# A change to a kernel

A Trainium2 kernel in Tile. Each change is traced through the code before it is run; then its result is given, and at the end why.

## The inputs

From the reference program:

~~~python
D_MODEL = 2048
BATCH = 1
SEQ = 256
DEPTH = 1
CHUNK = 64
Q_BLOCK = 128
ATT_HEADS = 4
ATT_HEAD_DIM = 128
ATT_V_DIM = 2 * ATT_HEAD_DIM
ATT_WIDTH = ATT_HEADS * ATT_V_DIM
ROPE_THETA = 10000.0
CONV_CH = D_MODEL - ATT_WIDTH
CONV_WIDTH = 31
QK_COLS = ATT_HEADS * 2 * ATT_HEAD_DIM
IN_COLS = 2 * QK_COLS + ATT_WIDTH + 2 * CONV_CH
MIX_WIDTH = ATT_WIDTH + CONV_CH
FFN_HIDDEN = int(math.ceil(8 * D_MODEL / 3 / 256) * 256)
EPS = 1e-6
LN_EPS = 1e-5
kernel_name = "hybrid_diffattn_conformerconv_block"
_drawn_inputs = setup_inputs
def setup_inputs(seed: int = 0) -> dict:
    key = jax.random.key(seed)
    ks = jax.random.split(key, 20)
    f32 = jnp.float32
    L = DEPTH
    d = ATT_HEAD_DIM
    nrm = lambda k, shape, s: jax.random.normal(k, shape, f32) * s
    return {
        "x": jax.random.normal(ks[0], (BATCH, SEQ, D_MODEL), f32),
        "norm1_g": 1.0 + nrm(ks[1], (L, D_MODEL), 0.02),
        "w_in": nrm(ks[2], (L, D_MODEL, IN_COLS), D_MODEL ** -0.5),
        "q_norm_g": 1.0 + nrm(ks[3], (L, d), 0.02),
        "k_norm_g": 1.0 + nrm(ks[4], (L, d), 0.02),
        "lambda_q1": nrm(ks[5], (L, d), 0.1),
        "lambda_k1": nrm(ks[6], (L, d), 0.1),
        "lambda_q2": nrm(ks[7], (L, d), 0.1),
        "lambda_k2": nrm(ks[8], (L, d), 0.1),
        "subln_g": 1.0 + nrm(ks[9], (L, ATT_V_DIM), 0.02),
        "conv_w": nrm(ks[10], (L, CONV_WIDTH, 1, CONV_CH), CONV_WIDTH ** -0.5),
        "conv_b": nrm(ks[11], (L, CONV_CH), 0.02),
        "conv_ln_g": 1.0 + nrm(ks[12], (L, CONV_CH), 0.02),
        "conv_ln_b": nrm(ks[13], (L, CONV_CH), 0.02),
        "w_out": nrm(ks[14], (L, MIX_WIDTH, D_MODEL), MIX_WIDTH ** -0.5),
        "norm2_g": 1.0 + nrm(ks[15], (L, D_MODEL), 0.02),
        "w_gate": nrm(ks[16], (L, D_MODEL, FFN_HIDDEN), D_MODEL ** -0.5),
        "w_up": nrm(ks[17], (L, D_MODEL, FFN_HIDDEN), D_MODEL ** -0.5),
        "w_down": nrm(ks[18], (L, FFN_HIDDEN, D_MODEL), FFN_HIDDEN ** -0.5),
    }
def setup_inputs(seed=0):
    import zlib
    import numpy as np
    out = dict(_drawn_inputs(seed))
    spreads = {}
    factors = {'norm1_g': 2.857,
     'q_norm_g': 5.88,
     'k_norm_g': 5.66,
     'lambda_k2': 3.823,
     'subln_g': 5.333,
     'conv_b': 3.369,
     'conv_ln_g': 6.362,
     'conv_ln_b': 7.004,
     'norm2_g': 4.373}
    for name, (base, spread) in spreads.items():
        noise = np.random.default_rng([zlib.crc32(name.encode()), seed]).standard_normal(out[name].shape)
        drawn = base * np.exp(spread * noise) if base else spread * noise
        out[name] = __import__('jax').numpy.asarray(drawn.astype(out[name].dtype))
    for name, factor in factors.items():
        out[name] = (out[name] * factor).astype(out[name].dtype)
    return out
~~~

## The kernel

This version passes the check below. Parts that the changes do not touch are left out, as marked.

~~~python
import math
from collections import deque
from contextlib import ExitStack
import numpy as np
import concourse.bass as bass
import concourse.tile as tile
from concourse import mybir
from concourse.masks import make_identity
from concourse._compat import with_exitstack
F32 = mybir.dt.float32
F32R = mybir.dt.float32r
AF = mybir.ActivationFunctionType
ALU = mybir.AluOpType
AX = mybir.AxisListType
P = 128
D = 2048
S = 256
NM = S // P
CHUNK = 64
H = 4
DH = 128
E = 2 * DH
CC = 1024
NCT = CC // P
W = 31
FF = 5632
KD = D // P
N = 512
LINE = 128
EPS = 1e-6
LN_EPS = 1e-5
LAMBDA_INIT = 0.8 - 0.6 * math.exp(0.0)
THETA = 10000.0
MASKED = -3.0e38
ROWS = (("norm1_g", "g1", KD), ("norm2_g", "g2", KD), ("subln_g", "sg", 2),
        ("conv_b", "cb", NCT), ("conv_ln_g", "lg", NCT), ("conv_ln_b", "lb", NCT))
VECS = ("q_norm_g", "k_norm_g", "lambda_q1", "lambda_k1", "lambda_q2", "lambda_k2")
NR = sum(n for _, _, n in ROWS)
AT = {key: sum(n for _, _, n in ROWS[:i]) for i, (_, key, _) in enumerate(ROWS)}
NK = 2
WARM = (14, 5)
XPARTS = (range(0, 2), range(2, 4), range(4, 8), range(8, 12), range(12, 16))
CONV_BLOCKS = (1, 1, 2, 2, 2)
AHEAD = 2
RAW_BUFS = 4
AUX = 4
LAG = (3, 2, 6)
HL_BUFS = 3
KTILE_US = 1.30
TAP_US = 0.396
CHAIN_US = 0.127
LO_US = 0.568
FGROUPS = (4, 4, 3)
HK = KD // 2
NS = 4
REST = [k for k in range(KD) if k % HK >= NS]
TWOS = [tuple(REST[i : i + 2]) for i in range(0, len(REST), 2)]
BY_DMA = TWOS[-1:]
ORDER = "sggsggsuusuu"
FIRST = "gugusgsusgsu"
Q1, Q6, Q7, Q5, Q2, Q4, Q3, QX = range(8)
PRODUCTS = ((Q1, 0, 5), (Q6, 5, 1), (Q7, 6, 2), (Q5, 4, 3), (Q2, 1, 6), (Q4, 3, 0), (Q3, 2, 4))
HI_AHEAD, LO_AHEAD = 3, 2
TO_TRANSPOSE = 5
def rope_constants():
    inv = np.float32(THETA) ** (-np.arange(0, DH, 2, dtype=np.float32) / np.float32(DH))
    ang = np.arange(S, dtype=np.float32)[:, None] * inv[None, :].astype(np.float32)
    c, s = np.cos(ang), np.sin(ang)
    return np.ascontiguousarray(
        np.stack([np.concatenate([c, c], -1), np.concatenate([-s, s], -1)], 1).astype(np.float32)
    )
@with_exitstack
def tile_block(
    ctx: ExitStack,
    tc: tile.TileContext,
    x, conv_w, gains, vecs, rope, wts, out, placed_at,
):
    nc = tc.nc
    PSUM = bass.MemoryType.PSUM
    act, dve, pool, pe, sp = nc.scalar, nc.vector, nc.gpsimd, nc.tensor, nc.sync
    const = ctx.enter_context(tc.tile_pool(name="const", bufs=1))
    small = ctx.enter_context(tc.tile_pool(name="small", bufs=4))
    lhs = ctx.enter_context(tc.tile_pool(name="lhs", bufs=KD // 2))
    wp = ctx.enter_context(tc.tile_pool(name="wp", bufs=4))
    early = ctx.enter_context(tc.tile_pool(name="early", bufs=2))
    prestack = ExitStack()
    pre = prestack.enter_context(tc.tile_pool(name="pre", bufs=2))
    acc_ps = ctx.enter_context(tc.tile_pool(name="acc", bufs=4, space=PSUM))
    aux_ps = ctx.enter_context(tc.tile_pool(name="aux", bufs=AUX, space=PSUM))
    h = [const.tile([P, D], F32, tag=f"h{m}", name=f"h{m}") for m in range(NM)]
    ident = const.tile([P, P], F32, tag="ident", name="ident")
    make_identity(nc, ident)
    neghalf = const.tile([P, 8], F32, tag="neghalf", name="neghalf")
    pool.memset(neghalf, -0.5)
    def warm_up(n):
        warm = aux_ps.tile([P, N], F32, tag="aux", name="ps_warm")
        for _ in range(n):
            pe.transpose(warm[:, :P], ident, ident)
    warm_up(WARM[0])
    rows = pre.tile([NR, P], F32, tag="rows", name="rows", bufs=1)
    act.dma_start(out=rows, in_=gains)
    act.copy(small.tile([P, 8], F32, tag="rsq", name="first"), neghalf)
    cols = const.tile([P, NR], F32, tag="cols", name="cols")
    def gain_columns():
        ps = aux_ps.tile([P, N], F32, tag="aux", name="ps_cols")
        pe.transpose(ps[:, :NR], rows, ident[:NR, :NR])
        act.copy(cols, ps[:, :NR])
    def col(key, k):
        return cols[:, AT[key] + k : AT[key] + k + 1]
    cw = pre.tile([P, LINE * 2], F32, tag="cw", name="cw", bufs=1)[:, : NCT * W].rearrange("p (c w) -> p c w", c=NCT)
    gcs = {}
    neg_lam = const.tile([P, 1], F32, tag="neg_lam", name="neg_lam")
    cw_rows = [pre.tile([W, N], F32, tag="va", name="cw_rows") for _ in range(CC // N)]
    rt = pre.tile([P, NM, 2, DH], F32, tag="vb", name="rt")
    gb = pre.tile([P, 2, DH], F32, tag="att", name="gb", bufs=4)
    lamv = pre.tile([P, 4, DH], F32, tag="vc", name="lamv")
    def late_loads():
        flat = conv_w.rearrange("o w i c -> (o w i) c")
        for i in range(CC // N):
            sp.dma_start(out=cw_rows[i], in_=flat[:, i * N : (i + 1) * N])
        for t, v in ((gb, vecs[:2]), (lamv, vecs[2:])):
            sp.dma_start(out=t, in_=v.rearrange("(o v) d -> o v d", o=1).to_broadcast(list(t.shape)))
        sp.dma_start(out=rt, in_=rope.rearrange("(m p) c d -> p m c d", p=P))
    def late_constants():
        late_loads()
        yield from lag(4)
        pw = aux_ps.tile([P, N], F32, tag="aux", name="ps_cw")
# ... lines 128 to 136 left out
        for i, key in enumerate("qk"):
            for m in range(NM):
                t = pre.tile([P, 2, DH], F32, tag=f"gcs{key}{m}", name=f"gcs{key}{m}", bufs=1)
# ... lines 140 to 143 left out
        lp = pre.tile([P, 2, DH], F32, tag="att", name="lp", bufs=4)
# ... lines 145 to 148 left out
    ls = const.tile([P, 2], F32, tag="ls", name="ls")
    def negative_lambda():
        le = const.tile([P, 2], F32, tag="le", name="le")
        act.activation(le, ls, AF.Exp)
        pool.tensor_tensor(neg_lam, le[:, 1:2], le[:, 0:1], ALU.subtract)
        pool.tensor_scalar(neg_lam, neg_lam, 1.0, -LAMBDA_INIT, ALU.mult, ALU.add)
    def rsqrt_mean(dst, ss, n, eps):
        k = dst.shape[-1]
        t = small.tile([P, 8], F32, tag="rsq", name="rsq")
        pool.tensor_scalar(t[:, :k], ss, 1.0 / n, eps, ALU.mult, ALU.add)
        pool.tensor_tensor(dst, t[:, :k], neghalf[:, :k], ALU.pow)
    halves = {}
    def lhs_pair(pfx, k):
        if k % 2 == 0:
            halves[pfx] = lhs_two(pfx, k)
        return tuple(t[:, k % 2, :] for t in halves[pfx])
    def lhs_two(pfx, k):
        return tuple(lhs.tile([P, 2, S], F32R, tag=f"l{x}", name=f"{pfx}{x}{k}") for x in ("hi", "lo"))
    def split_scaled(pair, src, scale):
        hi, lo = pair
        act.activation(hi, src, AF.Copy, scale=scale)
        dve.scalar_tensor_tensor(lo, src, scale, hi.bitcast(F32), ALU.mult, ALU.subtract)
    running = []
    def start(gen):
        running.append(gen)
    def resume():
        for g in list(running):
            if next(g, StopIteration) is StopIteration:
                running.remove(g)
    def lag(n):
        for _ in range(n):
            yield
    held = [0]
    def room(n, hold=0):
        while held[0] + n > AUX:
            yield
        held[0] += hold
# ... lines 186 to 188 left out
    def spend(us):
        credit[0] -= us
    def run_side():
        credit[0] = min(credit[0] + KTILE_US, KTILE_US)
        while side and credit[0] > 0:
            side_step()
    def side_step():
        two = side[:2]
        turn[0] += 1
        q = two[turn[0] % len(two)]
        spend(TAP_US if len(two) > 1 else TAP_US + CHAIN_US)
        q.popleft()()
        if not q:
            side.remove(q)
    chunks = []
    before = {}
    def block(w, cols, ks, xs, done=None, bkey=None, first=True, last=True, spare=False, cuts=()):
        ks = list(ks)
        cols = [(cols, N)] if isinstance(cols, int) else cols
        width = sum(n for _, n in cols)
        bkey = bkey if bkey is not None else ("b", len(chunks))
        i = 0
        cuts = list(cuts)
        while i < len(ks):
            part = ks[i : i + (cuts.pop(0) if cuts else NK * N // width)]
            i += len(part)
            chunks.append(dict(w=w, k0=part[0], nk=len(part), cols=cols, width=width, xs=xs, bkey=bkey,
                               first=part[0] == ks[0] and first, last=last and i == len(ks),
                               done=done if i == len(ks) else None, spare=spare, by_dma=False,
                               load=load_chunk, round=round_chunk,
                               split=split_chunk, multiply=multiply))
    next_weight = [0]
    def weights(parts):
        n = sum(w for _, _, _, w in parts)
        src = wts[next_weight[0] : next_weight[0] + P * n].rearrange("(p n) -> p n", n=n)
        placed_at.append((next_weight[0], n, parts))
        next_weight[0] += P * n
        return src
    def load_chunk(c):
        view = lambda t: t.rearrange("p (k n) -> p k n", n=c["width"])[:, : c["nk"]]
        c["view"] = view
        if c.get("spare_raw"):
            c["raw"] = view(early.tile([P, 4 * N], F32, tag="wb", name="raw")[:, : NK * N])
        else:
            c["raw"] = view(wp.tile([P, NK * N], F32, tag="raw", name="raw", bufs=RAW_BUFS))
        ks = c["ks"] if "ks" in c else range(c["k0"], c["k0"] + c["nk"])
        src = weights([(c["w"], k, col, n) for k in ks for col, n in c["cols"]])
        sp.dma_start(out=c["raw"].rearrange("p k n -> p (k n)"), in_=src)
    def round_chunk(c):
        c["hi"] = c["view"](wp.tile([P, NK * N], F32R, tag="whi", name="whi", bufs=HL_BUFS))
        act.copy(c["hi"], c["raw"])
        if c["by_dma"]:
            c["lo"] = c["view"](wp.tile([P, NK * N], F32R, tag="wlo", name="wlo", bufs=HL_BUFS))
            act.activation(c["lo"], c["raw"], AF.Copy, scale=-1.0)
            pool.dma_start(out=c["lo"], in_=c["raw"].bitcast(F32R), accum_op=ALU.add)
    def split_chunk(c):
        if not c["by_dma"]:
            c["lo"] = c["view"](wp.tile([P, NK * N], F32R, tag="wlo", name="wlo", bufs=HL_BUFS))
            dve.tensor_tensor(c["lo"], c["raw"], c["hi"].bitcast(F32), ALU.subtract)
            spend(LO_US * c["nk"] * c["width"] / N)
    def operand(xs, k):
        while (pair := xs(k)) is None:
            while side:
                side_step()
            resume()
        return pair
    accs = {}
    def multiply(c):
        hi, lo = c["hi"], c["lo"]
        key = c["bkey"]
        if c["first"]:
            if c["spare"]:
# ... lines 261 to 263 left out
                accs[key] = [aux_ps.tile([P, N], F32, tag="aux", name="acc") for _ in range(NM)]
            else:
                accs[key] = [acc_ps.tile([P, N], F32, tag="acc", name="acc") for _ in range(NM)]
        width = c["width"]
        ps = [t[:, :width] for t in accs[key]]
        nk = c["nk"]
        def first_half(m, j):
            ms = slice(m * P, (m + 1) * P)
            xhi, xlo = operand(c["xs"], c["k0"] + j)
            pe.matmul(ps[m], xhi[:, ms], hi[:, j, :], start=c["first"] and j == 0, stop=False)
            pe.matmul(ps[m], xlo[:, ms], hi[:, j, :], start=False, stop=False)
        def second_half(m, j):
            ms = slice(m * P, (m + 1) * P)
            xhi, _ = operand(c["xs"], c["k0"] + j)
            pe.matmul(ps[m], xhi[:, ms], lo[:, j, :], start=False, stop=c["last"] and j == nk - 1)
# ... lines 279 to 293 left out
        run_side()
        if c["done"]:
            start(c["done"](ps))
    def run_chunks():
        n = len(chunks)
        i = j = 0
        for t in range(n):
            hi_lead, lo_lead = lead(t)
            while j < min(i, t + 1 + lo_lead):
                chunks[j]["split"](chunks[j])
                j += 1
            while i < min(n, t + 1 + hi_lead):
                if i in before:
                    before[i]()
                chunks[i]["load"](chunks[i])
                chunks[i]["round"](chunks[i])
                i += 1
                if hi_lead == lo_lead:
                    chunks[j]["split"](chunks[j])
                    j += 1
            while j < min(n, t + 1 + lo_lead):
                chunks[j]["split"](chunks[j])
                j += 1
            chunks[t]["multiply"](chunks[t])
            if chunks[t].get("prompt") and chunks[t]["done"]:
                resume()
        while running:
            resume()
    xT = {}
    rstd1 = [const.tile([P, 1], F32, tag=f"rstd1_{m}", name=f"rstd1_{m}") for m in range(NM)]
    ss1 = [small.tile([P, D // N], F32, tag=f"ss1_{m}", name=f"ss1_{m}", bufs=1) for m in range(NM)]
    def square_sum(src, accum, **kw):
        junk = pre.tile([P, N], F32, tag="junk", name="junk", bufs=1)
        act.activation(junk[:, : src.shape[-1]], src, AF.Square, accum_out=accum, **kw)
    def x_load(ks):
        cs = slice(ks[0] * P, (ks[-1] + 1) * P)
        for m in range(NM):
            sp.dma_start(out=h[m][:, cs], in_=x[m * P : (m + 1) * P, cs])
    def x_part(ks):
        for k in ks:
            ps = aux_ps.tile([P, N], F32, tag="aux", name="ps_x")
            for m in range(NM):
                pe.transpose(ps[:, m * P : (m + 1) * P], h[m][:, k * P : (k + 1) * P], ident)
            xT[k] = lhs_pair("x", k)
            split_scaled(xT[k], ps[:, :S], col("g1", k))
    def x_rest():
        c = 0
        for part in XPARTS[1:]:
            x_part(part)
            yield
            yield
            if part[-1] % (N // P) == N // P - 1:
                for m in range(NM):
                    square_sum(h[m][:, c * N : (c + 1) * N], ss1[m][:, c : c + 1])
                c += 1
        for m in range(NM):
            ss = small.tile([P, 1], F32, tag="ss1", name="ss1")
            dve.tensor_reduce(ss, ss1[m], AX.X, ALU.add)
            rsqrt_mean(rstd1[m], ss, D, EPS)
        yield
        normed.append(True)
    normed = []
    NB = N // P
    HN = N // 2
    UP = NB * (S + W - 1)
    upad = [pre.tile([P, -(-UP // LINE) * LINE], F32, tag=f"upad{b}", name=f"upad{b}", bufs=1)[:, :UP].rearrange(
# ... lines 360 to 362 left out
    y = pre.tile([P, NCT, S], F32, tag="y", name="y", bufs=1)
    def glu_done(c0, nct, ps):
# ... lines 365 to 369 left out
        for m in range(NM):
            sig.append(pre.tile([P, HN], F32, tag="p1", name="sig"))
# ... lines 372 to 374 left out
        for m in range(NM):
            u = pre.tile([P, HN], F32, tag="wt", name="u", bufs=4)
# ... lines 377 to 381 left out
        pt = aux_ps.tile([P, 2, S], F32, tag="aux", name="ps_u")
# ... lines 383 to 392 left out
    def tap(k, ct):
        src = upad[ct // NB][:, ct % NB, k : k + S]
        wk = cw[:, ct, k : k + 1]
        dve.scalar_tensor_tensor(y[:, ct, :], src, wk, y[:, ct, :], ALU.mult, ALU.add)
        if k == W - 1:
            tapped[ct // NB] += 1
            if tapped[ct // NB] == NB:
                start(conv_back(ct // NB))
    tapped = [0, 0]
    ytok = {}
    stats = [small.tile([P, 2, dve.BN_STATS_DIM], F32, tag=f"stats{m}", name=f"stats{m}", bufs=1) for m in range(NM)]
    mixc = {}
    mixa = {}
    def conv_back(b):
# ... lines 407 to 409 left out
        for m in range(NM):
            pt = aux_ps.tile([P, N], F32, tag="aux", name="ps_y")
# ... lines 412 to 427 left out
        act.activation(small.tile([P, 8], F32, tag="rsq", name="first"), neghalf, AF.Silu)
        mv = small.tile([P, NM, 2], F32, tag="mv", name="mv")
        for m in range(NM):
            dve.bn_aggr(mv[:, m, :], stats[m].rearrange("p a b -> p (a b)"))
        lnr = small.tile([P, NM], F32, tag="lnr", name="lnr")
        rsqrt_mean(lnr, mv[:, :, 1], 1.0, LN_EPS)
        lnb = small.tile([P, NM], F32, tag="lnb", name="lnb")
# ... lines 435 to 441 left out
        for b in range(2):
            for t in range(NB // 2):
                yield from room(1)
                pt = aux_ps.tile([P, 2, S], F32, tag="aux", name="ps_ln")
# ... lines 446 to 449 left out
                for j in range(2):
                    ct = b * NB + 2 * t + j
                    z = pre.tile([P, S], F32, tag="p1", name="z")
                    act.activation(z, pt[:, j, :], AF.Silu, bias=col("lb", ct), scale=col("lg", ct))
                    hi = pre.tile([P, S], F32R, tag="mchi", name=f"mchi{ct}", bufs=NCT)
                    lo = pre.tile([P, S], F32R, tag="mclo", name=f"mclo{ct}", bufs=NCT)
# ... lines 456 to 460 left out
    v_sb = [pre.tile([P, H * E], F32, tag=f"v{m}", name=f"v{m}", bufs=1) for m in range(NM)]
    qkT = {key: pre.tile([P, 2 * H, S], F32, tag=f"{key}T", name=f"{key}T", bufs=1) for key in "qk"}
# ... lines 463 to 476 left out
    def qk_rows(key, b, m, ps):
        G = N // DH
        spend(1.65)
        ss = small.tile([P, G], F32, tag="ssq", name="ssq")
        for j in range(G):
            square_sum(ps[:, j * DH : (j + 1) * DH], ss[:, j : j + 1], scale=rstd1[m])
        f = small.tile([P, G], F32, tag="fq", name="fq")
# ... lines 484 to 486 left out
        qn = pre.tile([P, G, DH], F32, tag="va", name="qn")
# ... lines 488 to 490 left out
        t1 = pre.tile([P, G, DH], F32, tag="vb", name="t1")
        t2 = pre.tile([P, G, DH], F32, tag="vc", name="t2")
# ... lines 493 to 501 left out
        pt = aux_ps.tile([P, G, P], F32, tag="aux", name="ps_qk")
# ... lines 503 to 507 left out
    def attend_scores(hd):
# ... lines 509 to 511 left out
        for m in range(NM):
            L = (m + 1) * P
            sc = aux_ps.tile([P, 2, S], F32, tag="aux", name="ps_s")
# ... lines 515 to 521 left out
        for m in range(NM):
            L = (m + 1) * P
            sc = scs[m]
            dve.memset(sc[:CHUNK, :, L - CHUNK : L], MASKED)
            nmx = small.tile([P, 2], F32, tag="nmx", name="nmx")
# ... lines 527 to 530 left out
        for m in range(NM):
            L = (m + 1) * P
            pr = pre.tile([P, 2, S], F32, tag="pr", name="pr", bufs=4)
            sm = small.tile([P, 2], F32, tag="sm", name="sm")
# ... lines 535 to 542 left out
        for m in range(NM):
            r = small.tile([P, 2], F32, tag="r", name="r")
            dve.reciprocal(r, sms[m])
            a1 = small.tile([P, 1], F32, tag="a1", name="a1")
# ... lines 547 to 552 left out
        for m in range(NM):
            L = (m + 1) * P
            p1 = pre.tile([P, S], F32, tag="p1", name="p1")
# ... lines 556 to 559 left out
        for m in range(NM):
            L = (m + 1) * P
            wt = pre.tile([P, S], F32, tag="wt", name="wt", bufs=4)
# ... lines 563 to 567 left out
        pt = aux_ps.tile([P, 3, P], F32, tag="aux", name="ps_wt")
# ... lines 569 to 574 left out
    def v_done(b, ps):
        yield
        for m in range(NM):
            act.activation(v_sb[m][:, b * N : (b + 1) * N], ps[m], AF.Copy, scale=rstd1[m])
        yield
        for hd in (2 * b, 2 * b + 1):
            start(attend_values(hd))
            yield
    def attend_values(hd):
        while hd not in wTs:
# ... lines 585 to 588 left out
        o = aux_ps.tile([P, NM, E], F32, tag="aux", name="ps_o")
# ... lines 590 to 594 left out
        ss = small.tile([P, NM], F32, tag="sso", name="sso")
        for m in range(NM):
            square_sum(o[:, m, :], ss[:, m : m + 1])
        r = small.tile([P, NM], F32, tag="ro", name="ro")
        rsqrt_mean(r, ss, E, EPS)
        yield from lag(2)
        for m in range(NM):
            at_ = pre.tile([P, E], F32, tag="att", name="att", bufs=4)
# ... lines 603 to 607 left out
        pt = aux_ps.tile([P, 2, S], F32, tag="aux", name="ps_at")
# ... lines 609 to 611 left out
        for e in range(2):
            mixa[2 * hd + e] = lhs_pair("a", 2 * hd + e) if hd >= 2 else tuple(
                pre.tile([P, S], F32R, tag=t, name=t, bufs=4) for t in ("mahi", "malo"))
            split_scaled(mixa[2 * hd + e], pt[:, e, :], col("sg", e))
        spend(-0.9)
    hT = {}
    hn = []
    ss2 = [const.tile([P, 4], F32, tag=f"ss2_{m}", name=f"ss2_{m}") for m in range(NM)]
    rstd2 = [const.tile([P, 1], F32, tag=f"rstd2_{m}", name=f"rstd2_{m}") for m in range(NM)]
    def out_done(n, ps):
        cs = slice(n * N, (n + 1) * N)
        for m in range(NM):
            dve.tensor_tensor(h[m][:, cs], h[m][:, cs], ps[m], ALU.add)
        if n == 2:
            held[0] -= NM
        yield
        for t in range(0, N // P, 2):
            k = n * (N // P) + t
            yield from room(1)
            pt = aux_ps.tile([P, 2, S], F32, tag="aux", name="ps_h")
            for i in range(2):
                for m in range(NM):
                    pe.transpose(pt[:, i, m * P : (m + 1) * P], h[m][:, (k + i) * P : (k + i + 1) * P], ident)
            if k % HK == 0:
                hn.append(early.tile([P, HK, S], F32, tag="wb", name="hn"))
# ... lines 637 to 647 left out
        if n == D // N - 1:
            yield
            for m in range(NM):
                ss = small.tile([P, 1], F32, tag="ssh", name="ssh")
# ... lines 652 to 656 left out
            ffn["pool"] = ctx.enter_context(tc.tile_pool(name="ffn", bufs=1))
            start(make_forms())
    ffn = {}
    actT = {}
    sil = {}
    def silu_done(ps):
        yield
        for m in range(NM):
            sil[m] = ffn["pool"].tile([P, N], F32, tag=f"sum{m}", name="sil")
            act.activation(sil[m], ps[m], AF.Silu, scale=rstd2[m])
    def up_done(j, ps):
        fp = ffn["pool"]
        yield
        aa = []
        for m in range(NM):
            a = fp.tile([P, N], F32, tag=f"sum{2 + m}", name="a")
            dve.scalar_tensor_tensor(a, ps[m], rstd2[m], sil[m], ALU.mult, ALU.mult)
            aa.append(a)
        yield
        yield from transposed(j, aa)
    def transposed(j, aa):
        for t in range(N // P // 2):
            pool_, tag = (aux_ps, "aux") if j else (acc_ps, "acc")
            pt = pool_.tile([P, 2, S], F32, tag=tag, name="ps_a")
            for i in range(2):
                for m in range(NM):
                    c = (2 * t + i) * P
                    pe.transpose(pt[:, i, m * P : (m + 1) * P], aa[m][:, c : c + P], ident)
            hi, lo = lhs_two("a", j * (N // P) + 2 * t)
            act.copy(hi, pt)
            yield from lag(2)
            dve.tensor_tensor(lo, pt, hi.bitcast(F32), ALU.subtract)
            for i in range(2):
                actT[j * (N // P) + 2 * t + i] = (hi[:, i, :], lo[:, i, :])
            yield from lag(2 if j else 1)
    forms = {}
    def make_forms():
        fp = ffn["pool"]
        rep = fp.tile([P, S], F32, tag="sum1", name="rep")
# ... lines 696 to 698 left out
        ps = aux_ps.tile([P, N], F32, tag="aux", name="ps_r")
        for m in range(NM):
            pe.transpose(ps[:, m * P : (m + 1) * P], rep[:, m * P : (m + 1) * P], ident)
        yield
        rb = fp.tile([P, S], F32, tag="sum2", name="rb")
        act.copy(rb, ps[:, :S])
        yield
        for i in range(2):
            for k in range(0, HK, 4):
                t = hn[i][:, k : k + 4, :]
                dve.tensor_tensor(t, t, rb.unsqueeze(1).to_broadcast([P, 4, S]), ALU.mult)
                yield
        nr = HK - NS
        chi = fp.tile([P, 2 * nr, S], F32R, tag="chi", name="chi")
        clo = fp.tile([P, 2 * nr, S], F32R, tag="clo", name="clo")
        for i in range(2):
            act.copy(chi[:, i * nr : (i + 1) * nr], hn[i][:, NS:])
        yield
        for i in range(2):
            dve.tensor_tensor(clo[:, i * nr : (i + 1) * nr], hn[i][:, NS:],
                              chi[:, i * nr : (i + 1) * nr].bitcast(F32), ALU.subtract)
            yield
        forms.update(plain={k: (chi[:, i, :], clo[:, i, :]) for i, k in enumerate(REST)})
        a11, a21 = (hn[0][:, :NS, m * P : (m + 1) * P] for m in range(NM))
        a12, a22 = (hn[1][:, :NS, m * P : (m + 1) * P] for m in range(NM))
        fhi = fp.tile([P, 7, NS, P], F32R, tag="fhi", name="fhi")
        flo = fp.tile([P, 7, NS, P], F32R, tag="flo", name="flo")
        f = fp.tile([P, 7, NS, P], F32, tag="wh", name="sums", bufs=2)
        dve.scalar_tensor_tensor(f[:, 4], a21, -1.0, a22, ALU.mult, ALU.subtract)
        dve.scalar_tensor_tensor(f[:, 5], f[:, 4], -1.0, a11, ALU.mult, ALU.subtract)
        act.copy(fhi[:, 0], a11)
        act.copy(fhi[:, 1], a12)
        act.activation(fhi[:, 3], a22, AF.Copy, scale=-1.0)
        yield
        dve.tensor_tensor(f[:, 6], a11, a21, ALU.subtract)
        dve.tensor_tensor(f[:, 2], a12, f[:, 5], ALU.subtract)
        act.copy(fhi[:, 4:7], f[:, 4:7])
        act.copy(fhi[:, 2], f[:, 2])
        yield
        for i, a in ((0, a11), (1, a12)):
            dve.tensor_tensor(flo[:, i], a, fhi[:, i].bitcast(F32), ALU.subtract)
        yield
        dve.scalar_tensor_tensor(flo[:, 3], a22, -1.0, fhi[:, 3].bitcast(F32), ALU.mult, ALU.subtract)
        dve.tensor_tensor(flo[:, 2], f[:, 2], fhi[:, 2].bitcast(F32), ALU.subtract)
        yield
        dve.tensor_tensor(flo[:, 4:7], f[:, 4:7], fhi[:, 4:7].bitcast(F32), ALU.subtract)
        forms.update(hi=fhi, lo=flo)
    def load_pair(c):
        c["b"] = early.tile([P, 4, N], F32, tag="wb", name="wb")
        src = weights([(w, k, c["col"], N) for w in ("w_up", "w_gate") for k in (c["k"], c["k"] + HK)])
        sp.dma_start(out=c["b"].rearrange("p k n -> p (k n)"), in_=src)
    def round_pair(c):
        fp = ffn["pool"]
        assert "hi" in forms
        b = c["b"]
        c["t"] = t = fp.tile([P, 4, N], F32, tag="wt", name="wt")
        c["hi"] = fp.tile([P, 7, N], F32R, tag="wh", name="wh", bufs=2)
        dve.tensor_tensor(t[:, 2:4], b[:, 1:3], b[:, 0:1].to_broadcast([P, 2, N]), ALU.subtract)
        dve.tensor_tensor(t[:, 1], b[:, 1], t[:, 3], ALU.add)
        dve.tensor_tensor(t[:, 0], t[:, 1], b[:, 3], ALU.subtract)
        act.copy(c["hi"][:, 4:], b[:, 1:])
        act.copy(c["hi"][:, :4], t)
    def split_pair(c):
        c["lo"] = ffn["pool"].tile([P, 7, N], F32R, tag="wl", name="wl", bufs=2)
        dve.tensor_tensor(c["lo"][:, 4:], c["b"][:, 1:], c["hi"][:, 4:].bitcast(F32), ALU.subtract)
        dve.tensor_tensor(c["lo"][:, :4], c["t"], c["hi"][:, :4].bitcast(F32), ALU.subtract)
    def sum_bank(c, i):
        sums = c["sums"]
        if i not in sums:
            tag, pool_ = ("acc", acc_ps) if i < 4 else ("aux", aux_ps)
            sums[i] = pool_.tile([P, N], F32, tag=tag, name=f"q{i}")
        return sums[i]
    def multiply_pair(c):
        while "hi" not in forms:
            resume()
        fhi, flo, p = forms["hi"], forms["lo"], c["k"]
        for n, (q, f, w) in enumerate(c["products"]):
            ps = sum_bank(c, q)
            first, last = c["first"].get(q), c["last"].get(q)
            pe.matmul(ps, fhi[:, f, p, :], c["hi"][:, w], start=bool(first), stop=False)
            pe.matmul(ps, flo[:, f, p, :], c["hi"][:, w], start=False, stop=False)
            pe.matmul(ps, fhi[:, f, p, :], c["lo"][:, w], start=False, stop=bool(last))
            if n in (1, 3, 5):
                resume()
        resume()
        if c["done"]:
            start(c["done"](c["sums"]))
    def multiply_two(c):
        hi, lo = c["hi"], c["lo"]
        qs = (Q3, QX) if c["kind"] == "u" else (Q2, Q4)
        for i, k in enumerate(c["ks"]):
            x1, x2 = forms["plain"][k]
            for m, q in enumerate(qs):
                ms = slice(m * P, (m + 1) * P)
                ps = sum_bank(c, q)
                pe.matmul(ps, x1[:, ms], hi[:, i, :], start=i == 0 and bool(c["first"].get(q)), stop=False)
                pe.matmul(ps, x2[:, ms], hi[:, i, :], start=False, stop=False)
        resume()
        for m, q in enumerate(qs):
            ms = slice(m * P, (m + 1) * P)
            for i, k in enumerate(c["ks"]):
                pe.matmul(sum_bank(c, q), forms["plain"][k][0][:, ms], lo[:, i, :], start=False,
                          stop=i == 1 and bool(c["last"].get(q)))
        resume()
        if c["done"]:
            start(c["done"](c["sums"]))
    def fast_block(j, order, after_down):
        units, sums = [], {}
        left = dict(s=list(range(NS)), g=list(TWOS), u=list(TWOS))
        for kind in order:
            what = left[kind].pop(0)
            c = dict(kind=kind, sums=sums, done=None, first={}, last={})
            if kind == "s":
                c.update(k=what, col=j * N, load=load_pair, round=round_pair, split=split_pair,
                         multiply=multiply_pair, uses=[q for q, _, _ in PRODUCTS], products=PRODUCTS)
            else:
                c.update(ks=what, w="w_gate" if kind == "g" else "w_up", nk=2, width=N, cols=[(j * N, N)],
                         by_dma=j > 1 and what in BY_DMA,
                         load=load_chunk, round=round_chunk, split=split_chunk, multiply=multiply_two,
                         uses=(Q3, QX) if kind == "u" else (Q2, Q4))
            units.append(c)
        assert not any(left.values())
        if after_down:
            units[0]["products"] = PRODUCTS[4:] + PRODUCTS[:4]
        for q in range(8):
            users = [c for c in units if q in c["uses"]]
            users[0]["first"][q] = users[-1]["last"][q] = True
        [c for c in units if c["kind"] == "s"][-1]["done"] = products_done
        units[-1].update(done=lambda sums: block_done(j, sums), prompt=True)
        chunks.extend(units)
    halfway = {}
    def products_done(q):
        fp = ffn["pool"]
        w1, u2, u3, w4 = (fp.tile([P, N], F32, tag=f"sum{i}", name=f"sum{i}") for i in range(4))
# ... lines 833 to 842 left out
        act.activation(u3, u3, AF.Silu)
        halfway.update(g=(w1, u3), u=(u2, w4))
    def block_done(j, q):
        while "g" not in halfway:
            yield
        g, u = halfway.pop("g"), halfway.pop("u")
        for m, i in enumerate((Q3, QX)):
            dve.tensor_tensor(u[m], q[i], u[m], ALU.add)
        for m in range(NM):
            dve.tensor_tensor(u[m], u[m], g[m], ALU.mult)
        yield from lag(TO_TRANSPOSE)
        yield from transposed(j, u)
    def down_done(g, n, ps):
        cs = slice(n * N, (n + 1) * N)
        parts = 2 if g == len(FGROUPS) - 1 and n == D // N - 1 else 1
        for m in range(NM):
            for i in range(parts):
                w = N // parts
                ws = slice(i * w, (i + 1) * w)
                hs = slice(cs.start + i * w, cs.start + (i + 1) * w)
                dve.tensor_tensor(h[m][:, hs], h[m][:, hs], ps[m][:, ws], ALU.add)
                if g == len(FGROUPS) - 1:
                    (sp if n == D // N - 1 else pool).dma_start(out=out[m * P : (m + 1) * P, hs], in_=h[m][:, hs])
        yield
    QC, KC, VC, AC, GC = 0, 1024, 2048, 3072, 4096
    fx, fh, fa = xT.get, hT.get, actT.get
    fm = lambda k: mixa.get(k) if k < 8 else mixc.get(k - 8)
    c0 = 0
    for nct in CONV_BLOCKS:
        block("w_in", [(GC + c0 * P, nct * P), (AC + c0 * P, nct * P)], range(KD), fx,
              lambda ps, c0=c0, nct=nct: glu_done(c0, nct, ps), cuts=[len(p) for p in XPARTS] if c0 == 0 else ())
        c0 += nct
    for b in range(2):
        block("w_in", KC + b * N, range(KD), fx, lambda ps, b=b: qk_done("k", b, ps))
        block("w_in", QC + b * N, range(KD), fx, lambda ps, b=b: qk_done("q", b, ps))
    for b in range(2):
        block("w_in", VC + b * N, range(KD), fx, lambda ps, b=b: v_done(b, ps))
    for ks, first, last in ((range(0, 4), True, False), (range(4, 8), False, False), (range(8, 16), False, True)):
# ... lines 881 to 887 left out
    for g, nb in enumerate(FGROUPS):
        for j in range(j0, j0 + nb):
            if j:
                fast_block(j, FIRST if j == 1 else ORDER, j == j0)
                continue
            block("w_gate", j * N, range(KD), fh, silu_done)
            block("w_up", j * N, range(KD), fh, lambda ps, j=j: up_done(j, ps))
        for n in range(D // N):
            at = len(chunks)
            block("w_down", n * N, range(j0 * 4, (j0 + nb) * 4), fa, lambda ps, g=g, n=n: down_done(g, n, ps))
            for i, c in enumerate(chunks[at:]):
                c["prompt"] = True
                c["spare_raw"] = i % 3 == 2
        j0 += nb
    lead = lambda t: (1, 1) if t < len(XPARTS) else (HI_AHEAD, LO_AHEAD) if "kind" in chunks[t] else (AHEAD, AHEAD)
    for c, part in enumerate(XPARTS):
        before[c] = lambda part=part: x_load(part)
    before[0] = lambda: (x_load(XPARTS[0]), gain_columns(), x_part(XPARTS[0]), warm_up(WARM[1]), start(x_rest()))
    before[len(XPARTS)] = lambda: start(late_constants())
    run_chunks()
_FLAT = {"x": (S, D), "conv_w": (1, W, 1, CC)}
_WEIGHTS = {"w_in": (D, 5120), "w_out": (D, D), "w_gate": (D, FF), "w_up": (D, FF), "w_down": (FF, D)}
def kernel(**inputs):
    import concourse.bacc as _bacc
    from concourse.bass_utils import run_bass_kernel_spmd as _run
    nc = _bacc.Bacc("TRN2", target_bir_lowering=False, num_devices=1, dynamic_dma_scratch_size=512)
    arrays, args = {}, []
    given = {name: np.asarray(inputs[name]).reshape(shape) for name, shape in _FLAT.items()}
# ... lines 916 to 921 left out
    for name, a in given.items():
        a = np.ascontiguousarray(a)
        arrays[f"in_{name}_dram"] = a
        args.append(nc.dram_tensor(f"in_{name}_dram", a.shape, mybir.dt.from_np(a.dtype), kind="ExternalInput").ap())
    args.append(nc.dram_tensor("out_0_dram", (S, D), F32, kind="ExternalOutput").ap())
# ... lines 927 to 929 left out
    ws = {name: np.asarray(inputs[name], dtype=np.float32).reshape(shape) for name, shape in _WEIGHTS.items()}
    assert sum(P * n for _, n, _ in placed_at) == total
    for o, n, parts in placed_at:
        tiles = [ws[w][k * P : (k + 1) * P, col : col + c] for w, k, col, c in parts]
# ... lines 934 to 937 left out
~~~

## The check

Each version is built for the chip and then run in the instruction-level simulator with its race detector on. The run must end, and the outputs must be finite and agree with the reference within bounds. A version can fail by a data race, a semaphore race, a deadlock, NaN or inf, wrong values, a read of memory that it has not written, or a refusal by the build. The simulator fills memory that was never written with NaN and refuses most reads of bytes that still belong to an earlier tile. Tile gives a tile its slot at its first write; tiles of one tag take their slots in the order in which the code first writes them, while other ready work may be reordered; a deadlock over slots is found when the kernel is built. The race detector takes semaphore waits and drains, with what follows from them, as order. Queue order serves between TensorE's matmuls and transposes, except in the row-tile case below; on another engine it does not order a compute instruction's write after an earlier compute instruction's read, whatever the distance. It also counts as data races, when nothing orders them, two engines on one PSUM bank and 32-partition quadrant, reads included; two matmuls from different row tiles of one tiling mode into one bank and quadrant; and two Pool instructions in which different Q7 cores both read or both write the same 16 partitions, the cores being counted from each operand's start partition. A wait on an engine's compute instruction covers its earlier compute instructions. Most reads of SBUF or PSUM bytes last written under another tensor's name are refused, padding included.

## Change 1, to the kernel above

~~~diff
--- before.py
+++ after.py
@@ -42,10 +42,10 @@
 XPARTS = (range(0, 2), range(2, 4), range(4, 8), range(8, 12), range(12, 16))
 CONV_BLOCKS = (1, 1, 2, 2, 2)
 AHEAD = 2
-RAW_BUFS = 4
+RAW_BUFS = 5
 AUX = 4
 LAG = (3, 2, 6)
-HL_BUFS = 3
+HL_BUFS = 4
 KTILE_US = 1.30
 TAP_US = 0.396
 CHAIN_US = 0.127
@@ -55,12 +55,11 @@
 NS = 4
 REST = [k for k in range(KD) if k % HK >= NS]
 TWOS = [tuple(REST[i : i + 2]) for i in range(0, len(REST), 2)]
-BY_DMA = TWOS[-1:]
-ORDER = "sggsggsuusuu"
-FIRST = "gugusgsusgsu"
+ORDER = "sgGsgGsUUsUu"
+FIRST = "gugusgsUsGsU"
 Q1, Q6, Q7, Q5, Q2, Q4, Q3, QX = range(8)
 PRODUCTS = ((Q1, 0, 5), (Q6, 5, 1), (Q7, 6, 2), (Q5, 4, 3), (Q2, 1, 6), (Q4, 3, 0), (Q3, 2, 4))
-HI_AHEAD, LO_AHEAD = 3, 2
+LOAD_AHEAD, DMA_AHEAD, HI_AHEAD, LO_AHEAD = 5, 5, 3, 2
 TO_TRANSPOSE = 5
 def rope_constants():
     inv = np.float32(THETA) ** (-np.arange(0, DH, 2, dtype=np.float32) / np.float32(DH))
@@ -87,7 +86,7 @@
     pre = prestack.enter_context(tc.tile_pool(name="pre", bufs=2))
     acc_ps = ctx.enter_context(tc.tile_pool(name="acc", bufs=4, space=PSUM))
     aux_ps = ctx.enter_context(tc.tile_pool(name="aux", bufs=AUX, space=PSUM))
-    h = [const.tile([P, D], F32, tag=f"h{m}", name=f"h{m}") for m in range(NM)]
+    h = [pre.tile([P, D], F32, tag=f"h{m}", name=f"h{m}", bufs=1) for m in range(NM)]
     ident = const.tile([P, P], F32, tag="ident", name="ident")
     make_identity(nc, ident)
     neghalf = const.tile([P, 8], F32, tag="neghalf", name="neghalf")
@@ -296,24 +295,38 @@
             start(c["done"](ps))
     def run_chunks():
         n = len(chunks)
-        i = j = 0
+        loaded = split = 0
+        rounded = [0, 0]
+        def load(i):
+            if i in before:
+                before[i]()
+            chunks[i]["load"](chunks[i])
+        def do_round(which, until):
+            while rounded[which] < min(n, until):
+                c = chunks[rounded[which]]
+                if c["by_dma"] == bool(which):
+                    c["round"](c)
+                rounded[which] += 1
         for t in range(n):
-            hi_lead, lo_lead = lead(t)
-            while j < min(i, t + 1 + lo_lead):
-                chunks[j]["split"](chunks[j])
-                j += 1
-            while i < min(n, t + 1 + hi_lead):
-                if i in before:
-                    before[i]()
-                chunks[i]["load"](chunks[i])
-                chunks[i]["round"](chunks[i])
-                i += 1
-                if hi_lead == lo_lead:
-                    chunks[j]["split"](chunks[j])
-                    j += 1
-            while j < min(n, t + 1 + lo_lead):
-                chunks[j]["split"](chunks[j])
-                j += 1
+            load_lead, dma_lead, hi_lead, lo_lead = lead(t)
+            while split < min(rounded[0], t + 1 + lo_lead):
+                chunks[split]["split"](chunks[split])
+                split += 1
+            while loaded < min(n, t + 1 + load_lead):
+                load(loaded)
+                loaded += 1
+                if load_lead == lo_lead:
+                    do_round(1, loaded)
+                    do_round(0, loaded)
+                    chunks[split]["split"](chunks[split])
+                    split += 1
+            do_round(1, t + 1 + dma_lead)
+            do_round(0, t + 1 + hi_lead)
+            while split < min(n, t + 1 + lo_lead):
+                chunks[split]["split"](chunks[split])
+                split += 1
+            if t in fetch_at:
+                fetch_sums(fetch_at[t])
             chunks[t]["multiply"](chunks[t])
             if chunks[t].get("prompt") and chunks[t]["done"]:
                 resume()
@@ -622,6 +635,8 @@
         cs = slice(n * N, (n + 1) * N)
         for m in range(NM):
             dve.tensor_tensor(h[m][:, cs], h[m][:, cs], ps[m], ALU.add)
+        for m in range(NM):
+            pool.dma_start(out=out[m * P : (m + 1) * P, cs], in_=h[m][:, cs])
         if n == 2:
             held[0] -= NM
         yield
@@ -805,15 +820,16 @@
     def fast_block(j, order, after_down):
         units, sums = [], {}
         left = dict(s=list(range(NS)), g=list(TWOS), u=list(TWOS))
-        for kind in order:
+        for unit in order:
+            kind = unit.lower()
             what = left[kind].pop(0)
             c = dict(kind=kind, sums=sums, done=None, first={}, last={})
             if kind == "s":
-                c.update(k=what, col=j * N, load=load_pair, round=round_pair, split=split_pair,
+                c.update(k=what, col=j * N, by_dma=False, load=load_pair, round=round_pair, split=split_pair,
                          multiply=multiply_pair, uses=[q for q, _, _ in PRODUCTS], products=PRODUCTS)
             else:
                 c.update(ks=what, w="w_gate" if kind == "g" else "w_up", nk=2, width=N, cols=[(j * N, N)],
-                         by_dma=j > 1 and what in BY_DMA,
+                         by_dma=unit.isupper(),
                          load=load_chunk, round=round_chunk, split=split_chunk, multiply=multiply_two,
                          uses=(Q3, QX) if kind == "u" else (Q2, Q4))
             units.append(c)
@@ -852,17 +868,30 @@
             dve.tensor_tensor(u[m], u[m], g[m], ALU.mult)
         yield from lag(TO_TRANSPOSE)
         yield from transposed(j, u)
+    so_far, fetch_at = {}, {}
+    def fetch_sums(n):
+        so_far[n] = []
+        for m in range(NM):
+            t = ffn["pool"].tile([P, N], F32, tag=f"sum{n % 2 * NM + m}", name="so_far")
+            sp.dma_start(out=t, in_=out[m * P : (m + 1) * P, n * N : (n + 1) * N])
+            so_far[n].append(t)
     def down_done(g, n, ps):
         cs = slice(n * N, (n + 1) * N)
-        parts = 2 if g == len(FGROUPS) - 1 and n == D // N - 1 else 1
-        for m in range(NM):
+        if g < len(FGROUPS) - 1:
+            for m in range(NM):
+                t = ffn["pool"].tile([P, N], F32, tag=f"sum{n % 2 * NM + m}", name="part")
+                act.copy(t, ps[m])
+                pool.dma_start(out=out[m * P : (m + 1) * P, cs], in_=t, accum_op=ALU.add)
+            return
+        parts = 2 if n == D // N - 1 else 1
+        for m in range(NM):
+            t = so_far[n][m]
             for i in range(parts):
                 w = N // parts
                 ws = slice(i * w, (i + 1) * w)
                 hs = slice(cs.start + i * w, cs.start + (i + 1) * w)
-                dve.tensor_tensor(h[m][:, hs], h[m][:, hs], ps[m][:, ws], ALU.add)
-                if g == len(FGROUPS) - 1:
-                    (sp if n == D // N - 1 else pool).dma_start(out=out[m * P : (m + 1) * P, hs], in_=h[m][:, hs])
+                dve.tensor_tensor(t[:, ws], t[:, ws], ps[m][:, ws], ALU.add)
+                (sp if n == D // N - 1 else pool).dma_start(out=out[m * P : (m + 1) * P, hs], in_=t[:, ws])
         yield
     QC, KC, VC, AC, GC = 0, 1024, 2048, 3072, 4096
     fx, fh, fa = xT.get, hT.get, actT.get
@@ -894,12 +923,15 @@
             block("w_up", j * N, range(KD), fh, lambda ps, j=j: up_done(j, ps))
         for n in range(D // N):
             at = len(chunks)
+            if g == len(FGROUPS) - 1:
+                fetch_at[at + (0 if n else FGROUPS[g] * N // P // NK - 2)] = n
             block("w_down", n * N, range(j0 * 4, (j0 + nb) * 4), fa, lambda ps, g=g, n=n: down_done(g, n, ps))
             for i, c in enumerate(chunks[at:]):
                 c["prompt"] = True
                 c["spare_raw"] = i % 3 == 2
         j0 += nb
-    lead = lambda t: (1, 1) if t < len(XPARTS) else (HI_AHEAD, LO_AHEAD) if "kind" in chunks[t] else (AHEAD, AHEAD)
+    lead = lambda t: ((1,) * 4 if t < len(XPARTS) else (LOAD_AHEAD, DMA_AHEAD, HI_AHEAD, LO_AHEAD)
+                      if "kind" in chunks[t] else (AHEAD,) * 4)
     for c, part in enumerate(XPARTS):
         before[c] = lambda part=part: x_load(part)
     before[0] = lambda: (x_load(XPARTS[0]), gain_columns(), x_part(XPARTS[0]), warm_up(WARM[1]), start(x_rest()))
~~~

### Trace

1. The diff, in order.
- `RAW_BUFS` goes to 5 and `HL_BUFS` to 4 (tags `raw`, `whi`, `wlo`).
- `BY_DMA` goes; capitals in `ORDER` and `FIRST` mark DMA-split units; four leads replace two.
- `h` moves from `const` to `pre`.
- `run_chunks` separates loading, two rounding streams and splitting, and calls `fetch_sums`.
- `out_done` stores `h` to `out`.
- `fast_block` sets `by_dma` from case on the weight units, and to False on pair units.
- `down_done` copies PSUM to `sum*` tiles and accumulates them into `out`; the last group adds to fetched tiles.
- `fetch_at` is filled, and `lead` returns four values.

2. Space while `pre` is open, in bytes. `const` without `h` is about 1088 and `small` about 1984 with 32-byte padding. `lhs` is 8·2·2048 = 32768; `wp` is 20480+16384+16384 = 53248; `early` is 16384. Subtotal: 105472.
`pre`: rows 512, cw 1024, va 4096, vb 4096, vc 4096, att 4096, gcs 4096, junk 2048, upad 9216, y 8192, p1 2048, wt 4096, mchi and mclo 16384, v 8192, qT and kT 16384, pr 8192, mahi and malo 8192, h 16384. Subtotal: 121344.
The total is 226816. With 224 KiB active less the 512-byte scratch argument the limit is about 228,700, leaving about 1,900. Storage for `ytok` and `wTs` is in left-out lines; it may be views of existing tiles or new tags. This is an open risk, not a finding.

3. Space in the `ffn` phase: sum0-3 8192, chi and clo 16384, fhi and flo 28672, wh 28672, wt 8192, wl 28672, together 118784. With 105472 that is 224256, which fits. The earlier code gives 224256−12288+16384 = 228352 by the same count, just under about 228,700, which supports the limit.

4. Do four `whi` slots suffice when capitals are rounded before earlier lower-case units? At step t, live tiles are the non-`s` units in t..t+3 plus capitals at t+4, t+5. For `sgGsgGsUUsUu`: t=0 gives 3; t=1 to 5 give 4 each; t=6 to 9 give 3; t=10 (next block following) gives 4; t=11 gives 3. Before `w_down`, t=9 is 3, t=10 is `U u d d` = 4 and t=11 is 4. For `FIRST`, t=0 is `gugu` = 4, t=2 is 4, and the rest are at most 3. No step needs a fifth slot, so no early holder blocks an older chunk.

5. `wlo`: live are capitals in t..t+5 and lower-case weight units in t..t+2. In `ORDER`: t=0 and 1 give 3; t=2 holds 2,5,7 and 4, four; t=3 holds 5,7,8 and 4, four; t=4 the same; t=5 holds 5,7,8,10, four; later steps at most 3. `FIRST` peaks at 3. `HL_BUFS = 4` closes the cycle question.

6. `raw` and `wb`: at step t the first split loop reaches t+2 (only t+1 at the first step of a fast block entered from `w_up` or `w_down`), then loads reach t+5, so only t+3..t+5 (there t+2..t+5) can be unsplit: at most three `raw` of five and at most two `s` tiles (for example 4 and 6) of two `wb`. At `FIRST` index 0 the load of index 4 now comes one step earlier, needing a `hn` slot. The `hn` readers in `make_forms` do not depend on that load, and other ready work may proceed, so no cycle forms. Rounding of index 4 still falls at t=1, as with the old `HI_AHEAD`, so `assert "hi" in forms` meets the same timing.

7. Does the new scheduler loop skip a chunk? At t=0 all leads are 1: chunks 0 and 1 are each loaded, rounded, split. At t=5 chunks 6 and 7 follow. On entering a fast block at T, loaded = T+2, then loads reach T+5, DMA rounding T+5, other rounding T+3, splitting T+2. On leaving, loaded is t+5, so no load runs until it falls to t+2, where rounded and split also stand at t+2 and the equal-lead branch works on one index. `do_round` passes over the other kind, and a capital's `lo` exists before its empty split. The counts of s, g and u are four each, so `assert not any(left.values())` holds.

8. Is `h` read after `pre` closes? `ffn` opens in the last `out_done`; the close is presumably in its left-out lines. `down_done` no longer names `h`; the new stores precede every yield. Earlier `out_done` generators start earlier and take room first. The DMA read of `h` belongs to that tile's release.

9. Accumulation into `out`: the Trainium skill, on DMA rules, requires an accumulating DMA to wait for the earlier DMA's semaphore on the same bytes. Is there such a wait even if only tile dependencies counted? The first store reads `h`; `ffn` tiles cover almost all of `pre`'s bytes, including those that `h` leaves, so forms, then products, then parts follow the store's completion. The group-1 `part` tiles come after `sum*` slots that group 0's DMAs must release. `fetch_sums` writes the same tags, so it follows group 1's accumulates, including n=0 and 1 through n=2 and 3 in those slots. The final store depends on the fetched tile. Every pair is ordered by completion.

10. Operands: ACT reads PSUM and writes SBUF; GpSimd issues the accumulate, which the skill's DMA page assigns to SWDGE; both sides are fp32. Parts read SBUF, never PSUM.

11. `fetch_at` for group 2: six chunks per n, so n=0 fetches at base+4, the others at base+6, 12, 18. Slots: n=0 sum0/1, n=1 sum2/3, n=2 sum0/1 after n=0's stores are written in code at base+5 by `prompt`. At base+4 the last block's `u` in sum1 may still be awaiting transposes; those do not need the fetch, so it simply waits. `so_far[n]` is set before `down_done` in every case. Could the early `return` break `down_done`? The later `yield` keeps it a generator, and `resume` drops it after one step.

12. Values: `out` = residual + group 0 + group 1, then group 2 is added on chip. Each n column is stored once before being accumulated. No addend is lost or doubled. DMA-split units give raw − hi as before, only more often.

13. Weighing: no certain fault emerges. The remaining risks are the margin of about 1,900 bytes with unseen `ytok` and `wTs` storage, which the build would refuse, and the ordering of DRAM accumulates. The riskiest new access is `pool.dma_start(out=out[...], in_=t, accum_op=ALU.add)`, closed by the reuse of `tag=f"sum{n % 2 * NM + m}"` and the release of `h`. The forecast is a pass.

Verdict before the run: it passes the check (chance of passing: 77 in 100).

### Result

The version passed the check. It also gave the right result on a Trainium2 chip.

## Why change 1 passed

A near version deadlocked:

~~~text
DeadlockException: Deadlock detected!
Tile sum0_7976 (needed by I-7980, InstTensorCopy from kernel.py::850) is waiting for a slot of tag 'sum0' (without tag= or offset=, a tile's tag is its name) of pool 'ffn' (bufs=1); all of that tag's slots are held by so_far_7902.
Tile acc_8015 (needed by I-8017, InstMatmult from kernel.py::274) is waiting for a slot of tag 'acc' (without tag= or offset=, a tile's tag is its name) of pool 'acc' (bufs=4); all of that tag's slots are held by q0_7722, q1_7726, q2_7730, q3_7734.
If the tiles on a line above must be live at the same time, raise bufs= for their tag or give some of them another tag.
[cut]
~~~

From that version to this one (the hunks that bear on the fault; 10 others are left out):

~~~diff
--- before.py
+++ after.py
@@ -328,4 +326,6 @@
                 chunks[split]["split"](chunks[split])
                 split += 1
+            if t in fetch_at:
+                fetch_sums(fetch_at[t])
             chunks[t]["multiply"](chunks[t])
             if chunks[t].get("prompt") and chunks[t]["done"]:
@@ -870,5 +869,5 @@
         yield from lag(TO_TRANSPOSE)
         yield from transposed(j, u)
-    so_far = {}
+    so_far, fetch_at = {}, {}
     def fetch_sums(n):
         so_far[n] = []
@@ -926,5 +925,5 @@
             at = len(chunks)
             if g == len(FGROUPS) - 1:
-                before[at] = lambda n=n: fetch_sums(n)
+                fetch_at[at + (0 if n else FGROUPS[g] * N // P // NK - 2)] = n
             block("w_down", n * N, range(j0 * 4, (j0 + nb) * 4), fa, lambda ps, g=g, n=n: down_done(g, n, ps))
             for i, c in enumerate(chunks[at:]):
~~~

The place most likely to break is the order of first writes to `sum0`, a tag with one slot (`bufs=1`). In the near version `before[at] = lambda n=n: fetch_sums(n)` ran when the first `w_down` chunk was loaded. If that version had the `LOAD_AHEAD` of 5 and the `ORDER` printed here (its other hunks are left out), that is at index 7 of the last fast block, while its last `s` unit is index 9. So `so_far` took `sum0` before the tile of `products_done` did. It is released only after `down_done`, which needs `actT`, hence `block_done`, hence `products_done`.

The message matches: `sum0_7976`, needed by I-7980, waits on `so_far_7902`, and `acc` is held by q0 to q3, which `products_done` likely reads (its lines are left out).

Here `fetch_at[at + (0 if n else FGROUPS[g] * N // P // NK - 2)] = n` puts the first fetch at 3·512//128//2 − 2 = 4, before `chunks[t]["multiply"](chunks[t])` of chunk 4. By then `products_done` has been started and resumed, so its first writes come earlier in code, likely all of them. The later fetches stand at multiply time, after the stores of earlier `n`.

The deciding rule is from the checker's description: tiles of one tag take slots in code order of first write.

The trace in hindsight. Step 11 decided it: it placed the fetch at base+4 and saw that the tiles it waits for do not need it. It did not test the earlier placement at load time that the near version shows to deadlock. Step 2 (unseen `ytok` and `wTs` storage), step 8 ("presumably in its left-out lines") and step 9's closing order of DRAM accumulates rest on left-out lines or a guess. The pass settles that the space fits and that the simulator saw no race on `out`; the chip run gave the right result.

To carry over. When a prefetch into a single-slot tag shared with intermediate results is hung on a load that runs several units ahead, check that its first write comes after the last intermediate's first write whose result its own release needs.
